# A change to a kernel

A Trainium2 kernel in raw Bass. Each change is traced through the code before it is run; then its result is given, and at the end why.

## The inputs

From the reference program:

~~~python
D_MODEL = 2048
BATCH = 1
SEQ = 256
DEPTH = 2
CHUNK = 64
N_MIXERS = 3
NORM_EPS = 1e-6
NEG = -1e30
D_FF = -(-8 * D_MODEL // (3 * 256)) * 256
CONV_WIDTH = 31
MLA_HEADS = D_MODEL // 128
Q_LORA_RANK = 512
KV_LORA_RANK = 512
QK_NOPE_DIM = 128
QK_ROPE_DIM = 64
V_HEAD_DIM = 128
MLA_ROPE_THETA = 10000.0
Q_BLOCK = 128
SWA_HEAD_DIM = 64
SWA_HEADS = D_MODEL // SWA_HEAD_DIM
SWA_KV_HEADS = SWA_HEADS // 8
WINDOW = 128
WINDOW_CHUNKS = WINDOW // CHUNK
SWA_ROPE_THETA = 150000.0
N_CONV_LAYERS = len(range(0, DEPTH, N_MIXERS))
N_MLA_LAYERS = len(range(1, DEPTH, N_MIXERS))
N_SWA_LAYERS = len(range(2, DEPTH, N_MIXERS))
kernel_name = 'hybrid_chunk_causal_conv_mla_swa_encoder'
~~~

The reference program's inputs, by name, type and shape:

~~~text
x: float32 [1, 256, 2048]
positions: int32 [1, 256]
attn_norm_g: float32 [2, 2048]
ffn_norm_g: float32 [2, 2048]
final_norm_g: float32 [2048]
conv_w_pw1: float32 [1, 2048, 4096]
conv_b_pw1: float32 [1, 4096]
conv_w_dw: float32 [1, 31, 2048]
conv_b_dw: float32 [1, 2048]
conv_ln_g: float32 [1, 2048]
conv_ln_b: float32 [1, 2048]
conv_w_pw2: float32 [1, 2048, 2048]
conv_b_pw2: float32 [1, 2048]
mla_w_dq: float32 [1, 2048, 512]
mla_q_norm_g: float32 [1, 512]
mla_w_uq: float32 [1, 512, 3072]
mla_w_dkv: float32 [1, 2048, 576]
mla_kv_norm_g: float32 [1, 512]
mla_w_ukv: float32 [1, 512, 4096]
mla_w_o: float32 [1, 2048, 2048]
swa_w_qkv: float32 [0, 2048, 2560]
swa_b_qkv: float32 [0, 2560]
swa_sinks: float32 [0, 32]
swa_w_o: float32 [0, 2048, 2048]
swa_b_o: float32 [0, 2048]
ffn_w_gate: float32 [2, 2048, 5632]
ffn_w_up: float32 [2, 2048, 5632]
ffn_w_down: float32 [2, 5632, 2048]
~~~

## The kernel

This version passes the check below. Parts that the changes do not touch are left out, as marked.

~~~python
from contextlib import ExitStack
import numpy as np
import concourse.bass as bass
from concourse import mybir
from concourse.alu_op_type import AluOpType as ALU
F32 = mybir.dt.float32
F32R = mybir.dt.float32r
I32 = mybir.dt.int32
ACT = mybir.ActivationFunctionType
AX = mybir.AxisListType
P = 128
D = 2048
S = 256
TT = S // P
KT = D // P
DFF = 5632
CH = 512
GK = 4
KG = KT // GK
# ... lines 20 to 24 left out
CC = D // CH
# ... lines 26 to 32 left out
WHOLE = 2
# ... lines 34 to 39 left out
LT = LORA // P
QH = NOPE + ROPE
# ... lines 42 to 87 left out
R_ATTN, R_FFN, R_LNG, R_LNB, R_BDW, R_QN, R_KVN = 0, 32, 64, 80, 96, 112, 116
R_ALL = 120
# ... lines 90 to 102 left out
def encoder(nc, x, positions, attn_norm_g, ffn_norm_g, final_norm_g, conv_w_pw1, conv_b_pw1, conv_w_dw,
# ... lines 104 to 106 left out
    with ctx:
        def sb(name, shape, dt=F32):
            return ctx.enter_context(nc.sbuf_tensor(name, shape, dt))
        def sem(name):
            return ctx.enter_context(nc.semaphore(name))
        resid = sb("resid", [P, TT, D])
        with nc.sbuf_tensor("s_hi", [P, 4, GK, P], F32R) as s_hi:
            with nc.sbuf_tensor("s_lo", [P, 4, GK, P], F32R) as s_lo:
                pass
        ytmp = sb("ytmp", [P, TT, D])
        x_hi = sb("x_hi", [P, KT, S], F32R)
        with nc.sbuf_tensor("x_f", [P, WHOLE * GK, S], F32) as x_f:
            pass
        x_lo = sb("x_lo", [P, KT, S], F32R)
        raw = sb("raw", [P, RING, GK * CH])
        w_hi = sb("w_hi", [P, RING, GK * CH], F32R)
        w_lo = sb("w_lo", [P, RING, GK * CH], F32R)
        with nc.sbuf_tensor("diag_last", [P, 2, PE_TAPS_LAST, P], F32) as diag_last:
# ... lines 125 to 128 left out
        scratch = sb("scratch", [P, 3584])
        ident = sb("ident", [P, P])
        tap_col = sb("tap_col", [P, TAPS, KT])
        vec_col = sb("vec_col", [P, R_ALL])
        bias1_col = sb("bias1_col", [P, 2 * KT])
# ... lines 134 to 141 left out
        rstd = sb("rstd", [P, 2])
        newton = sb("newton", [P, 2])
        bn = sb("bn", [P, TT, HALVES, 6])
        mv = sb("mv", [P, TT, 2])
        shift = sb("shift", [P, TT])
        nmax = sb("nmax", [P, 4])
        esum = sb("esum", [P, 4])
        erec = sb("erec", [P, 4])
        ps = ctx.enter_context(nc.psum_tensor("ps", [P, 8, 512], F32))
# ... lines 151 to 156 stand in the diff
        acc = scratch[:, o:o + CM * S].rearrange("p (m s) -> p m s", m=CM)
        glu_sig = scratch[:, o + CM * S:o + 2 * CM * S].rearrange("p (m s) -> p m s", m=CM)
        z_buf, z_sig, z_act = [scratch[:, 1024 * n:1024 * n + 1024].rearrange("p (b f) -> p b f", b=2)
                               for n in range(3)]
        ff_sig = scratch[:, 0:1024].rearrange("p (t f) -> p t f", t=TT)
        ff_h = scratch[:, 1024:2048].rearrange("p (t f) -> p t f", t=TT)
        x_sum = scratch[:, 0:2048].rearrange("p (k s) -> p k s", k=2 * GK)
        s_sum = ytmp[:, 1, :].rearrange("p (n k s) -> p n k s", n=4, k=GK)
        q1, q5, q167 = [scratch[:, 2048 + CH * n:2560 + CH * n] for n in range(3)]
        qT = scratch[:, 0:512].rearrange("p (a s) -> p a s", a=2)
        kT = scratch[:, 512:1024].rearrange("p (a s) -> p a s", a=2)
        v_sb = scratch[:, 1024:1536].rearrange("p (t f) -> p t f", t=TT)
        q_raw = scratch[:, 1536:1792]
        prob = scratch[:, 2048:2816].rearrange("p (a f) -> p a f", a=2)
        pT = scratch[:, 2816:3584].rearrange("p (a f) -> p a f", a=2)
        krT = ytmp[:, 1, 1024:1280]
        mask = ytmp[:, 1, 1280:1664]
        rope_a = ytmp[:, 0, 1024:1280]
        rope_b = ytmp[:, 0, 1280:1536]
        lat_junk = ytmp[:, 0, 1024:1536]
        swap = ytmp[:, 1, 1792:1920]
        twice = ytmp[0:ROPE, 0, 1536:1664]
        swap_twice = ytmp[0:ROPE, 0, 1664:1792]
        k_raw = ytmp[0:ROPE, 0, 1792:2048]
        rstd_rows = ytmp[:, 0, 1792:2048].rearrange("p (t c) -> p t c", t=TT)
        c_q = ytmp[:, :, 0:LORA]
        c_kv = ytmp[:, :, LORA:2 * LORA]
        out_t = out[0].rearrange("(t p) d -> p t d", p=P)
        def hi32(ap):
            return ap.bitcast(F32)
        x_in = [sem(f"x_in{t}") for t in range(TT)]
# ... lines 188 to 199 left out
        consts = sem("consts")
        vec_t = sem("vec_t")
        vec_done = sem("vec_done")
        chain = sem("chain")
        turn_ready = sem("turn_ready")
        rope_ready = sem("rope_ready")
        sq_act = sem("sq_act")
        rstd_ready = sem("rstd_ready")
# ... lines 208 to 215 stand in the diff
        glu_done = sem("glu_done")
        conv_step = sem("conv_step")
        diag_done = sem("diag_done")
        row_done = sem("row_done")
        conv_tr = sem("conv_tr")
        prod_done = sem("prod_done")
        prod_added = sem("prod_added")
# ... lines 223 to 275 left out
        def wait_lo(eng, g, i=None, per=0):
            if KG <= g < G_ADDED:
                eng.wait_ge(lo_added[g % RING], 16 * (g // KG if g % KG >= WHOLE else 1))
# ... lines 279 to 317 left out
        def _(sp):
# ... lines 319 to 330 left out
            x_t = x[0].rearrange("(t p) d -> p t d", p=P)
            for t in range(TT):
                sp.dma_start(resid[:, t, :], x_t[:, t, :]).then_inc(x_in[t], 16)
            w1 = conv_w_pw1[0].rearrange("(k p) (h n) -> p k h n", p=P, h=2)
            def pw1_loads(s):
                for j in range(KG):
# ... lines 337 to 342 left out
                    dst = raw[:, slot, :].rearrange("p (k h n) -> p k h n", k=GK, h=2)
# ... lines 344 to 361 left out
            def ffn_loads(l):
# ... lines 363 to 375 left out
                for n, w in ((0, wg), (1, wu)):
                    for j in range(KG):
                        f_load(KG * n + j, tile_rows(w, slice(GK * j, GK * j + GK), slice(0, CH)))
# ... lines 379 to 396 left out
            for j in range(KG):
                load(tile_rows(mla_w_dq[0], slice(GK * j, GK * j + GK), slice(0, CH)), G_DQ + j)
            for j in range(KG):
                load(tile_rows(mla_w_dkv[0], slice(GK * j, GK * j + GK), slice(0, CH)), G_DKV + j)
            load(tile_rows(mla_w_dkv[0], slice(0, KT), slice(LORA, LORA + ROPE)), G_KR, cols=ROPE, tiles=KT)
            def pair_loads(g, h, i=None, per=0, step=0):
# ... lines 403 to 405 left out
                dst = raw[:, slot, 0:LT * 2 * QH].rearrange("p (k n) -> p k n", k=LT)
                for part, r0, r1 in ((slice(0, 2 * NOPE), 0, NOPE), (slice(2 * NOPE, 2 * QH), NOPE, QH)):
                    for a in range(2):
                        col = base * (2 * QH) + 2 * QH * h + QH * a + r0
                        n0 = part.start + (r1 - r0) * a
                        sp.dma_start(dst[:, :, n0:n0 + r1 - r0], tile_rows(mla_w_uq[0], slice(0, LT), bass.ds(col, r1 - r0))
# ... lines 412 to 421 left out
            for t in range(TT):
                sp.wait_ge(rows_dve, t + 1)
                sp.dma_start(out_t[:, t, D // 2:], ytmp[:, t, D // 2:]).then_inc(stored, 16)
            sp.wait_ge(stored, 16 * 2 * TT)
        @block.gpsimd
        def _(pool):
            pool.memset(ident[:, :], 0.0).then_inc(consts, 1)
            pool.wait_ge(consts, 1)
# ... lines 430 to 435 stand in the diff
                slot = g % RING
                pool.wait_ge(neg_done, split_no(g) - SPLIT + 1)
                pool.dma_start(hi32(w_lo[:, slot, :]), raw[:, slot, :], accum_op=ALU.add).then_inc(lo_added[slot], 16)
            def conv_sums(s):
                u = s % 2
                both = acc[:, 2 * u:2 * u + 2, :].rearrange("p m s -> p (m s)")
                for n in range(1, PROD_TAPS[s]):
# ... lines 443 to 450 left out
            for s in range(HALVES):
                if s == HALVES - 1:
                    for j in range(WHOLE):
                        conv_low(G_PW2 + j)
                    conv_low(G_PW2 + WHOLE)
                else:
                    conv_low(G_PW1 + KG * (s + 1) + WHOLE)
# ... lines 458 to 469 left out
            pool.wait_ge(rstd_ready, RSTD[3])
            pool.wait_ge(prod_added, PROD_ADD[HALVES])
            half = ROPE // 2
            eye = ident[:, :].rearrange("p (h r) -> p h r", h=2)
            swap2 = swap.rearrange("p (h r) -> p h r", h=2)
            pool.tensor_scalar(swap2[:, :, 0:half], eye[:, :, half:ROPE], -1.0, None, ALU.mult).then_inc(swaps, 1)
            pool.tensor_copy(swap2[:, :, half:ROPE], eye[:, :, 0:half]).then_inc(swaps, 1)
            pool.wait_ge(swaps, 2)
            for n in range(2):
                pool.tensor_copy(twice[:, ROPE * n:ROPE * n + ROPE], ident[0:ROPE, 0:ROPE]).then_inc(swaps, 1)
# ... lines 480 to 486 left out
            for idx, (n, t) in enumerate(FINAL):
                pool.wait_ge(out_added, ADDED[5] + TT * CC * (FC - 1) + idx + 1)
                pool.tensor_tensor(ytmp[:, t, CH * n:CH * n + CH], resid[:, t, CH * n:CH * n + CH],
                                   row_bc[:, CH * n:CH * n + CH], ALU.mult).then_inc(scaled_g, 1)
        @block.scalar
        def _(act):
            for n, (dst, src) in enumerate(small_inputs()):
                act.dma_start(dst, src).then_inc(vec_in if n < VECS else small_in, 16)
            act.wait_ge(consts, 2)
            act.activation(esum[:, 0:1], ident[:, 0:1], ACT.Square).then_inc(warm, 1)
            act.wait_ge(warm, 1)
            def hi(g, i=None, per=0):
                slot = g % RING
                act.wait_ge(raw_in[slot], val(LANDED * (g // RING + 1), i, LANDED * per // RING))
                if G_DQ <= g < G_DQ + RING:
                    wait_f_used(act, 0, F_LAST + g - G_DQ)
                elif g >= KG and not in_float32(g - RING):
                    act.wait_ge(group_used, val(g - RING + 1, i, per))
                act.activation(w_hi[:, slot, :], raw[:, slot, :], ACT.Copy).then_inc(hi_done, 1)
            def hi_and_negative(g):
# ... lines 507 to 525 stand in the diff
                    if kk % 2 == 0:
                        act.wait_ge(x_tr, XT[norm] + k // 2 + 1)
                    act.activation(x_hi[:, k, :], ps[:, TBANK[norm][n] + kk // 2, S * (kk % 2):S * (kk % 2) + S],
                                   ACT.Copy, scale=vec_col[:, gain + k:gain + k + 1]).then_inc(xhi_done, 1)
            def norm(norm, gain, done=0):
                for n in range(done, CC):
# ... lines 532 to 541 stand in the diff
                for w in range(PE_TAPS_LAST):
                    act.activation(diag_last[:, mm, w, :], ident[:, :], ACT.Copy,
                                   scale=tap_col[:, w, KT - 2 + mm:KT - 1 + mm]).then_inc(diag_done, 1)
            def gate_sigmoid(s):
                u = s % 2
                act.wait_ge(group_used, G_PW1 + KG * s + KG)
                if s >= 2:
                    act.wait_ge(glu_done, 2 * (s - 1))
                for mm in range(2):
                    col = KT + 2 * s + mm
                    act.activation(glu_sig[:, 2 * u + mm, :], ps[:, 2 * u + 1, S * mm:S * mm + S], ACT.Sigmoid,
                                   bias=bias1_col[:, col:col + 1]).then_inc(glu_sig_done, 1)
            def products(s, n0, n1):
                u = s % 2
                for n in range(n0, min(n1, PROD_TAPS[s])):
# ... lines 557 to 563 left out
                    for mm in range(2):
                        m, tile = 2 * u + mm, 2 * s + mm
                        act.wait_ge(glu_done, tile + 1)
                        dst = acc[:, m, :] if n == 0 else prod_slot(s, n)[:, S * mm:S * mm + S]
                        act.activation(dst, vbuf[:, m, w:w + S], ACT.Copy, scale=tap_col[:, w, tile:tile + 1]
                                       ).then_inc(prod_done, 1)
            def rows_out(s):
                for t in range(TT):
# ... lines 572 to 574 left out
                    act.activation(ytmp[:, t, CH // 2 * s:CH // 2 * (s + 1)], ps[:, conv_bank(s) + t, 0:CH // 2],
                                   ACT.Copy).then_inc(row_done, 1)
# ... lines 577 to 589 left out
            act.wait_ge(rstd_ready, 2)
            for c in range(CC):
                if c == CC - 1:
                    act.wait_ge(row_done, TT * HALVES)
                act.activation(ytmp[:, 0, CH * c:CH * c + CH], ytmp[:, 0, CH * c:CH * c + CH], ACT.Identity,
                               bias=shift[:, 0:1], scale=rstd[:, 0:1]).then_inc(y_act, 1)
            def gain_and_sigmoid(b):
                act.wait_ge(x_tr, XT[1] + b + 1)
                if b >= 2:
                    act.wait_ge(z_act_done, b - 1)
                for kk in range(2):
                    k = 2 * b + kk
                    act.activation(z_buf[:, b % 2, S * kk:S * kk + S], ps[:, b, S * kk:S * kk + S], ACT.Identity,
                                   bias=vec_col[:, R_LNB + k:R_LNB + k + 1],
                                   scale=vec_col[:, R_LNG + k:R_LNG + k + 1]).then_inc(z_done, 1)
# ... lines 605 to 607 left out
            for b in range(KT // 2):
# ... lines 609 to 611 left out
                act.activation(x_hi[:, 2 * b:2 * b + 2, :].rearrange("p k s -> p (k s)"), z_act[:, b % 2, :],
                               ACT.Copy).then_inc(xhi_done, 2)
            def f_hi(l, q):
# ... lines 615 to 621 left out
                act.activation(f_w_tile(w_hi, l, q), f_raw_tile(l, q), ACT.Copy).then_inc(f_hi_done, 1)
# ... lines 623 to 627 left out
            act.wait_ge(xlo_done, norm_counts(1) + KT)
            act.dma_start(pos_i.bitcast(I32), positions[0:1, :].to_broadcast([P, S])).then_inc(pos_in, 16)
            square(0)
            def ffn(l):
                def gate_sig(c):
                    for t in range(TT):
# ... lines 634 to 637 left out
                        act.activation(ff_sig[:, t, :], ps[:, t, :], ACT.Sigmoid,
                                       scale=rstd[:, t:t + 1]).then_inc(ff_sig_done, 1)
                def hidden(c):
                    for b in range(2):
                        act.wait_ge(ff_tr, 2 * (FC * l + c) + b + 1)
                        act.activation(a_hi[:, 0, 2 * b:2 * b + 2, :].rearrange("p k s -> p (k s)"), ps[:, 4 + b, :],
                                       ACT.Copy).then_inc(ahi_done, 1)
# ... lines 645 to 649 left out
                act.wait_ge(rstd_ready, RSTD[(2, 5)[l]])
                act.wait_ge(s_sum_done, l + 1)
                act.activation(s_hi[:, :, :, :].rearrange("p n k s -> p (n k s)"), ytmp[:, 1, :],
                               ACT.Copy).then_inc(s_hi_done, 1)
                gate_sig(0)
                parts_hi(1, Q1, Q3, Q5)
                for c in range(1, FC):
                    parts_hi(c, D0, D1)
                    wait_f_used(act, l, f_pos(c, Q1))
                    act.activation(q1, ps[:, 0, :], ACT.Copy).then_inc(q1_done, 1)
                    hidden(c - 1)
                    wait_f_used(act, l, f_pos(c, Q5))
                    act.activation(q5, ps[:, 3, :], ACT.Copy).then_inc(q5_done, 1)
                    parts_hi(c, Q6, D2, Q7, D3, Q2, G2)
                    wait_f_used(act, l, f_pos(c, Q7))
                    act.activation(q167, ps[:, 1, :], ACT.Copy).then_inc(q167_done, 1)
# ... lines 666 to 687 left out
            def latent(which, bank):
                dst = c_q if which == 0 else c_kv
                act.wait_ge(rstd_ready, RSTD[3])
                act.activation(dst[:, 0, :], ps[:, bank, :], ACT.Square, scale=rstd[:, 0:1],
                               accum_out=stat[:, 0:1]).then_inc(sq_act, 1)
                act.wait_ge(rstd_ready, 5 + which)
                act.activation(dst[:, 0, :], ps[:, bank, :], ACT.Copy, scale=rcomb[:, 0:1]).then_inc(y_act, 1)
            def latent_hi(which, bank, gain):
                for k in range(LT):
                    if k % 2 == 0:
                        act.wait_ge(lat_tr, 2 * which + k // 2 + 1)
                    act.activation(a_hi[:, which, k, :], ps[:, bank + k // 2, S * (k % 2):S * (k % 2) + S], ACT.Copy,
                                   scale=vec_col[:, gain + k:gain + k + 1]).then_inc(ahi_done, 1)
# ... lines 701 to 712 left out
            def pair_project(g, h, i=None):
                hi(g + 3, i, 4)
                act.wait_ge(group_used, val(g + 1, i, 4))
                act.activation(qT.rearrange("p a s -> p (a s)"), ps[:, 0, :], ACT.Copy).then_inc(qk_done, 1)
                hi(g + 4, i, 4)
                act.wait_ge(group_used, val(g + 2, i, 4))
                act.activation(kT.rearrange("p a s -> p (a s)"), ps[:, 2, :], ACT.Copy).then_inc(qk_done, 1)
            def pair_out(h, i=None):
                for a in range(2):
                    act.wait_ge(prob_tr, val(2 * h + a + 1, i, 4))
                    act.activation(pT[:, a, :], ps[:, 6 + a, 0:3 * P], ACT.Copy).then_inc(pT_done, 1)
                for a in range(2):
                    act.wait_ge(pv_done, val(2 * h + a + 1, i, 4))
                    dst = x_hi[:, 2 * h + a, :] if i is None else \
                        x_hi[:, bass.ds(i * 4 + 2 * h + a, 1), :].rearrange("p k s -> p (k s)")
                    act.activation(dst, ps[:, 6 + a, 0:S], ACT.Copy).then_inc(xhi_done, 1)
# ... lines 729 to 750 left out
            for idx, (n, t) in enumerate(FINAL):
                act.wait_ge(out_added, ADDED[5] + TT * CC * (FC - 1) + idx + 1)
                act.wait_ge(sq_act, SQ[5] + idx)
                act.activation(ff_sig[:, t, :], resid[:, t, CH * n:CH * n + CH], ACT.Square,
                               accum_out=ssq[:, t, n:n + 1]).then_inc(sq_act, 1)
                if (n, t) in TILE_END:
                    act.wait_ge(scaled_g, idx + 1)
                    act.wait_ge(rstd_ready, RSTD[6] + t)
                    act.activation(ytmp[:, t, 0:D // 2], ytmp[:, t, 0:D // 2], ACT.Copy,
                                   scale=rstd[:, t:t + 1]).then_inc(rows_act, 1)
                    act.wait_ge(rows_act, t + 1)
                    act.dma_start(out_t[:, t, 0:D // 2], ytmp[:, t, 0:D // 2]).then_inc(stored, 16)
        @block.vector
        def _(dve):
# ... lines 765 to 769 left out
            def lo(g, i=None, per=0):
                dve.wait_ge(hi_done, val(split_no(g) + 1, i, per))
                dve.tensor_tensor(w_lo[:, g % RING, :], raw[:, g % RING, :], hi32(w_hi[:, g % RING, :]),
                                  ALU.subtract).then_inc(lo_dve, 1)
            def f_lo(l, q):
                dve.wait_ge(f_hi_done, F_ALL * l + q + 1)
                dve.tensor_tensor(f_w_tile(w_lo, l, q), f_raw_tile(l, q), hi32(f_w_tile(w_hi, l, q)),
                                  ALU.subtract).then_inc(f_lo_done, 1)
            def inv_sqrt(root=rstd, c=slice(0, TT)):
                link(dve.tensor_scalar(newton[:, c].bitcast(I32), stat[:, c].bitcast(I32), 1, None, ALU.logical_shift_right))
                link(dve.tensor_scalar(root[:, c].bitcast(I32), newton[:, c].bitcast(I32), -1.0, float(0x5F3759DF),
                                       ALU.mult, ALU.add))
                for step in range(3):
                    link(dve.scalar_tensor_tensor(newton[:, c], root[:, c], -0.5, root[:, c], ALU.mult, ALU.mult))
                    link(dve.tensor_tensor(newton[:, c], newton[:, c], stat[:, c], ALU.mult))
                    last = dve.scalar_tensor_tensor(root[:, c], newton[:, c], 1.5, root[:, c], ALU.add, ALU.mult)
# ... lines 786 to 788 left out
            def mean_square(n, width):
                dve.wait_ge(sq_act, n)
                link(dve.tensor_scalar(stat[:, :], stat[:, :], 1.0 / width, EPS, ALU.mult, ALU.add))
            def chunk_lo(norm, n, gain):
                for kk in range(GK):
                    k = GK * n + kk
                    if kk % 2 == 0:
                        dve.wait_ge(xhi_done, norm_counts(norm) + k + 2)
                    dve.scalar_tensor_tensor(x_lo[:, k, :], ps[:, TBANK[norm][n] + kk // 2, S * (kk % 2):S * (kk % 2) + S],
                                             vec_col[:, gain + k:gain + k + 1], hi32(x_hi[:, k, :]),
                                             ALU.mult, ALU.subtract).then_inc(xlo_done, 1)
            def square_sum(norm):
                link(dve.tensor_tensor_reduce(out=ytmp[:, 1, :], in0=resid[:, 1, :], in1=resid[:, 1, :], scale=1.0,
                                              scalar=0.0, op0=ALU.mult, op1=ALU.add, accum_out=stat[:, 1:2]))
                mean_square(SQ[norm], D)
                inv_sqrt().then_inc(rstd_ready, 1)
# ... lines 805 to 825 stand in the diff
                dve.wait_ge(vec_done, 3)
            def norm(norm, gain, done=0):
                for n in range(done, CC):
                    chunk_lo(norm, n, gain)
                dve.wait_ge(out_added, ADDED[norm])
                square_sum(norm)
# ... lines 832 to 839 stand in the diff
            def conv_half(s):
                u = s % 2
                dve.wait_ge(group_used, G_PW1 + KG * s + KG)
                for mm in range(2):
                    m, tile = 2 * u + mm, 2 * s + mm
                    dve.wait_ge(glu_sig_done, tile + 1)
                    dve.scalar_tensor_tensor(vbuf[:, m, HALO:], ps[:, 2 * u, S * mm:S * mm + S],
                                             bias1_col[:, tile:tile + 1], glu_sig[:, m, :],
                                             ALU.add, ALU.mult).then_inc(glu_done, 1)
                w0 = dve_tap0(s)
                bank = [ps[:, 6 + u, S * mm:S * mm + S] for mm in range(2)]
                for w in range(w0, TAPS):
                    for mm in range(2):
                        m, tile = 2 * u + mm, 2 * s + mm
                        if w == w0:
                            dve.wait_ge(glu_done, tile + 1)
                            dve.tensor_scalar(bank[mm], vbuf[:, m, w:w + S], tap_col[:, w, tile:tile + 1],
                                              vec_col[:, R_BDW + tile:R_BDW + tile + 1],
                                              ALU.mult, ALU.add).then_inc(conv_step, 1)
                            continue
                        dve.wait_ge(conv_step, DVE_STEP[s] + 2 * (w - w0) + mm - 1)
                        dve.scalar_tensor_tensor(bank[mm], vbuf[:, m, w:w + S], tap_col[:, w, tile:tile + 1],
                                                 bank[mm], ALU.mult, ALU.add).then_inc(conv_step, 1)
# ... lines 863 to 869 left out
            def row_stats(s):
                for t in range(TT):
                    if s < HALVES - 1:
                        dve.wait_ge(row_done, TT * s + t + 1)
                        src = ytmp[:, t, CH // 2 * s:CH // 2 * (s + 1)]
                    else:
                        dve.wait_ge(conv_tr, TT * s + t + 1)
                        src = ps[:, conv_bank(s) + t, 0:CH // 2]
# ... lines 878 to 888 left out
            dve.scalar_tensor_tensor(shift[:, :], mv[:, :, 0], -1.0, rstd[:, :], ALU.mult, ALU.mult).then_inc(rstd_ready, 1)
            for c in range(CC):
                if c == CC - 1:
                    dve.wait_ge(row_done, TT * HALVES)
                dve.tensor_scalar(ytmp[:, 1, CH * c:CH * c + CH], ytmp[:, 1, CH * c:CH * c + CH], mv[:, 1, 0:1],
                                  rstd[:, 1:2], ALU.subtract, ALU.mult).then_inc(y_dve, 1)
            def silu(b):
                dve.wait_ge(z_sig_done, b + 1)
                if b >= 2:
                    dve.wait_ge(xlo_done, norm_counts(1) + 2 * b - 2)
                dve.tensor_tensor(z_act[:, b % 2, :], z_buf[:, b % 2, :], z_sig[:, b % 2, :],
                                  ALU.mult).then_inc(z_act_done, 1)
            silu(0)
            for b in range(KT // 2):
                if b < KT // 2 - 1:
                    silu(b + 1)
                dve.wait_ge(xhi_done, norm_counts(1) + 2 * b + 2)
                dve.tensor_tensor(x_lo[:, 2 * b:2 * b + 2, :].rearrange("p k s -> p (k s)"), z_act[:, b % 2, :],
                                  hi32(x_hi[:, 2 * b:2 * b + 2, :]).rearrange("p k s -> p (k s)"),
                                  ALU.subtract).then_inc(xlo_done, 2)
            def rope_angle():
                dve.wait_ge(xlo_done, norm_counts(1) + KT)
# ... lines 911 to 923 left out
            def rope_reduced(quarter, dst, n):
# ... lines 925 to 929 left out
                dve.tensor_scalar(dst[:, :], frac, 3.1415925, -3.1415925, ALU.min, ALU.max).then_inc(turn_ready, 1)
# ... lines 931 to 972 left out
            def final_rows_and_norm():
                for idx, (n, t) in enumerate(FINAL):
# ... lines 975 to 978 left out
                    if (n, t) in TILE_END:
                        dve.wait_ge(sq_act, SQ[5] + idx + 1)
                        link(dve.tensor_reduce(stat[:, t:t + 1], ssq[:, t, :], AX.X, ALU.add))
                        link(dve.tensor_scalar(stat[:, t:t + 1], stat[:, t:t + 1], 1.0 / D, EPS, ALU.mult, ALU.add))
                        inv_sqrt(c=slice(t, t + 1)).then_inc(rstd_ready, 1)
                        dve.wait_ge(rstd_ready, RSTD[6] + t)
                        dve.wait_ge(scaled_g, idx + 1)
                        dve.tensor_scalar(ytmp[:, t, D // 2:], ytmp[:, t, D // 2:], rstd[:, t:t + 1], None,
                                          ALU.mult).then_inc(rows_dve, 1)
            def ffn(l):
                def hidden(c):
                    for b in range(2):
                        dve.wait_ge(ahi_done, AHI[l] + 2 * c + b + 1)
                        dve.tensor_tensor(a_lo[:, 0, 2 * b:2 * b + 2, :].rearrange("p k s -> p (k s)"), ps[:, 4 + b, :],
                                          hi32(a_hi[:, 0, 2 * b:2 * b + 2, :]).rearrange("p k s -> p (k s)"),
                                          ALU.subtract).then_inc(alo_done, 1)
                def gate_mul(c):
                    for t in range(TT):
                        dve.wait_ge(ff_sig_done, 2 * (FC * l + c) + t + 1)
                        dve.scalar_tensor_tensor(ff_h[:, t, :], ps[:, t, :], rstd[:, t:t + 1], ff_sig[:, t, :],
                                                 ALU.mult, ALU.mult).then_inc(ff_h_done, 1)
                def up_mul(c):
                    for t in range(TT):
# ... lines 1002 to 1006 left out
                        dve.scalar_tensor_tensor(ff_h[:, t, :], ps[:, 2 + t, :], rstd[:, t:t + 1], ff_h[:, t, :],
                                                 ALU.mult, ALU.mult).then_inc(ff_h_done, 1)
# ... lines 1009 to 1014 left out
                def x_sums():
# ... lines 1016 to 1018 left out
                    dve.wait_ge(xlo_done, norm_counts((2, 5)[l]) + 2 * GK)
# ... lines 1020 to 1024 left out
                def x_sums_lo():
                    dve.wait_ge(s_hi_done, l + 1)
                    dve.tensor_tensor(s_lo[:, :, :, :].rearrange("p n k s -> p (n k s)"), ytmp[:, 1, :],
                                      hi32(s_hi[:, :, :, :]).rearrange("p n k s -> p (n k s)"),
                                      ALU.subtract).then_inc(s_done, 1)
                def mix_q1_q6(c):
# ... lines 1031 to 1036 left out
                    dve.tensor_tensor(q5, q5, ps[:, 1, :], ALU.subtract).then_inc(mixed, 1)
                    dve.wait_ge(mixed, 4 * n + 2)
                    dve.tensor_tensor(ps[:, 2, :], ps[:, 2, :], q5, ALU.add).then_inc(mixed, 1)
                def mix_q7(c):
                    dve.wait_ge(q167_done, chunk_no(l, c) + 1)
                    dve.tensor_tensor(ps[:, 3, :], ps[:, 3, :], q167, ALU.subtract).then_inc(mixed, 1)
# ... lines 1043 to 1091 left out
            def latent(which, bank):
                dst = c_q if which == 0 else c_kv
# ... lines 1094 to 1098 left out
                dve.tensor_tensor(rcomb[:, :], rlat[:, :], rstd[:, :], ALU.mult).then_inc(rstd_ready, 1)
                dve.tensor_scalar(dst[:, 1, :], dst[:, 1, :], rlat[:, 1:2], None, ALU.mult).then_inc(y_dve, 1)
            def latent_lo(which, bank, gain):
                for k in range(LT):
                    if k % 2 == 0:
                        dve.wait_ge(ahi_done, 2 * FC + LT * which + k + 2)
                    dve.scalar_tensor_tensor(a_lo[:, which, k, :], ps[:, bank + k // 2, S * (k % 2):S * (k % 2) + S],
                                             vec_col[:, gain + k:gain + k + 1], hi32(a_hi[:, which, k, :]),
                                             ALU.mult, ALU.subtract).then_inc(alo_done, 1)
            dve.wait_ge(rstd_ready, RSTD[3])
# ... lines 1109 to 1120 left out
            dve.tensor_tensor(k_raw, ps[0:ROPE, 4, 0:S], rope_b[0:ROPE, :], ALU.mult).then_inc(kr_raw_done, 1)
# ... lines 1122 to 1129 left out
            def pair_raw(g, h, i=None):
# ... lines 1131 to 1133 left out
                dve.tensor_tensor(rope_a, q_raw, cosT[:, :], ALU.mult).then_inc(q_raw_done, 1)
# ... lines 1135 to 1139 left out
            def pair_out(h, i=None):
                for a in range(2):
                    dve.wait_ge(xhi_done, val(norm_counts(4) + 2 * h + a + 1, i, 4))
                    dst, high = (x_lo[:, 2 * h + a, :], x_hi[:, 2 * h + a, :]) if i is None else \
                        (x_lo[:, bass.ds(i * 4 + 2 * h + a, 1), :].rearrange("p k s -> p (k s)"),
                         x_hi[:, bass.ds(i * 4 + 2 * h + a, 1), :].rearrange("p k s -> p (k s)"))
                    dve.tensor_tensor(dst, ps[:, 6 + a, 0:S], hi32(high), ALU.subtract).then_inc(xlo_done, 1)
# ... lines 1147 to 1149 left out
            def pair_queries(h, i=None):
                dve.wait_ge(qr_swapped, val(h + 1, i, 2))
                dve.tensor_tensor(rope_b, ps[:, 1, S:2 * S], sinT[:, :], ALU.mult).then_inc(q_raw_done, 1)
# ... lines 1153 to 1156 left out
            def pair_softmax(h, i=None):
                for a in range(2):
                    dve.wait_ge(scored, val(2 * h + a + 1, i, 4))
                    dve.scalar_tensor_tensor(prob[:, a, :], ps[:, 4 + a, 0:3 * P], SM_SCALE, mask,
                                             ALU.mult, ALU.add).then_inc(prob_done, 1)
# ... lines 1162 to 1168 left out
                for a in range(2):
                    for q, (lo_, hi_) in enumerate(((0, P), (P, 3 * P))):
                        dve.tensor_scalar(prob[:, a, lo_:hi_], prob[:, a, lo_:hi_], erec[:, 2 * a + q:2 * a + q + 1],
                                          None, ALU.mult).then_inc(prob_done, 1)
# ... lines 1173 to 1194 left out
            norm(5, R_FFN + KT)
            ffn(1)
        @block.tensor
        def _(pe):
            def w_rows(tensor, slot, cols=CH):
                return tensor[:, slot, 0:(GK * CH // cols) * cols].rearrange("p (k n) -> p k n", n=cols)
            def product(dst, pairs, first, last, skip=False):
                for n, (lhsT, rhs) in enumerate(pairs):
                    ins = pe.matmul(dst, lhsT, rhs, start=first and n == 0, stop=last and n == len(pairs) - 1,
# ... lines 1204 to 1207 left out
            def token_group(g, i, per, j, dst, xh, xl, kt0, n_groups, x_count=None):
                wait_lo(pe, g, i, per)
                slot = g % RING
                wh, wl = w_rows(w_hi, slot), w_rows(w_lo, slot)
                for kk in range(GK):
                    if x_count is not None and kk % 2 == 0:
                        pe.wait_ge(xlo_done, x_count + kt0 + kk + 2)
                    for t in range(TT):
                        k = kt0 + kk
                        ins = product(dst[t],
# ... lines 1218 to 1235 stand in the diff
                    for kk in range(2):
                        for t in range(TT):
                            k = GK * n + 2 * b + kk
# ... lines 1239 to 1246 stand in the diff
                pe.transpose(ps[:, 6, 0:2 * KT], bias1_row, ident[0:2 * KT, 0:2 * KT])
                for q in range(4):
# ... lines 1249 to 1255 stand in the diff
                    if j == 1 and s >= 2:
                        conv_rows(s - 2)
                    g = G_PW1 + KG * s + j
                    if j < WHOLE:
                        pe.wait_ge(raw_in[g % RING], LANDED * (g // RING + 1))
                        w = w_rows(raw, g % RING)
                    else:
# ... lines 1263 to 1270 stand in the diff
                            bias_and_taps()
                    if s >= 2 and j == 0:
                        pe.wait_ge(glu_done, 2 * (s - 1))
                    for kk in range(GK):
                        k = GK * j + kk
                        for m in range(CM):
                            cols = slice(P * m, P * m + P)
                            if j < WHOLE:
                                pairs = [(w[:, kk, cols], x_f[:, k, :])]
                            else:
                                pairs = [(wh[:, kk, cols], x_hi[:, k, :]), (wh[:, kk, cols], x_lo[:, k, :]),
                                         (wl[:, kk, cols], x_hi[:, k, :])]
                            ins = product(ps[:, 2 * u + m // 2, S * (m % 2):S * (m % 2) + S], pairs,
                                          k == 0 and m % 2 == 0, k == KT - 1, skip=True)
                    ins.then_inc(group_used, 1)
            def conv_rows(s):
# ... lines 1287 to 1290 left out
                for t in range(TT):
                    for mm in range(2):
                        ins = pe.transpose(ps[:, conv_bank(s) + t, P * mm:P * mm + P], acc[:, 2 * u + mm, P * t:P * t + P],
                                           ident[:, :])
                    ins.then_inc(conv_tr, 1)
            def conv_rows_last():
# ... lines 1297 to 1306 left out
                for t in range(TT):
                    for mm in range(2):
                        ins = product(ps[:, conv_bank(s) + t, P * mm:P * mm + P],
                                      [(acc[:, 2 + mm, P * t:P * t + P], ident[:, :])], False, True, skip=True)
                    ins.then_inc(conv_tr, 1)
            for s in range(HALVES):
                channel_half(s)
# ... lines 1314 to 1320 stand in the diff
                        between()
                    token_group(g0 + j, None, 0, j, [ps[:, t, :] for t in range(TT)], x_hi, x_lo, GK * j, KG,
                                x_count=x_count)
                with pe.Fori(0, CC - 1) as i:
                    dst = [ps[:, bass.ds(i * TT + TT + t, 1), :].rearrange("p b n -> p (b n)") for t in range(TT)]
                    for j in range(KG):
                        token_group(g0 + KG + j, i, KG, j, dst, x_hi, x_lo, GK * j, KG)
            square(G_PW2, norm_counts(1))
            def ffn(l, x_count, added):
                def three_of(q, dst, lhs, first, last):
                    wh, wl = w_rows(w_hi, ring_slot(l, f_w(q))), w_rows(w_lo, ring_slot(l, f_w(q)))
                    for kk in range(GK):
                        ah, al = lhs(kk)
                        ins = product(ps[:, dst, :], three(ah, al, wh[:, kk, :], wl[:, kk, :]), first and kk == 0,
                                      last and kk == GK - 1, skip=True)
                    return ins
                def x_tile(j, t):
                    toks = slice(P * t, P * t + P)
                    return lambda kk: (x_hi[:, GK * j + kk, toks], x_lo[:, GK * j + kk, toks])
                def s_tile(n):
                    return lambda kk: (s_hi[:, n - 1, kk, :], s_lo[:, n - 1, kk, :])
                def first_half(part):
                    for j in range(KG):
# ... lines 1344 to 1346 left out
                        if part == 0:
                            pe.wait_ge(xlo_done, x_count + GK * (j + 1))
# ... lines 1349 to 1356 left out
                def strassen(c, p, dst, lhs, first=False):
                    wait_f_lo(pe, l, f_pos(c, p))
                    three_of(f_pos(c, p), dst, lhs, first, False).then_inc(f_used, 1)
# ... lines 1360 to 1366 left out
                def hidden(c):
                    pe.wait_ge(ff_h_done, 4 * (FC * l + c) + 4)
                    for b in range(2):
                        pe.wait_ge(out_added, added + TT * CC * (c - 1) + 5 + b)
                        for kk in range(2):
                            for t in range(TT):
                                m = 2 * b + kk
                                ins = pe.transpose(ps[:, 4 + b, S * kk + P * t:S * kk + P * t + P],
                                                   ff_h[:, t, P * m:P * m + P], ident[:, :])
# ... lines 1376 to 1435 left out
                def between(n):
                    if n == 3:
                        pe.wait_ge(xlo_done, norm_counts(3) + GK)
# ... lines 1439 to 1452 left out
            pe.wait_ge(xlo_done, norm_counts(3) + 2 * GK)
            for j in range(KG):
                if j == 1:
                    residual_transposes(3, 3, ADDED[3] - TT * CC)
                pe.wait_ge(xlo_done, norm_counts(3) + GK * (j + 1))
                token_group(G_DQ + j, None, 0, j, [ps[:, t, :] for t in range(TT)], x_hi, x_lo, GK * j, KG)
            for j in range(KG):
                token_group(G_DKV + j, None, 0, j, [ps[:, 2 + t, :] for t in range(TT)], x_hi, x_lo, GK * j, KG)
            def latent_transposes(src, bank):
                for b in range(2):
                    for kk in range(2):
                        for t in range(TT):
                            k = 2 * b + kk
# ... lines 1466 to 1473 stand in the diff
                ins = pe.matmul(ps[:, 7, P * t:P * t + P], rstd_rows[:, t, :], ident[:, :], start=True, stop=True)
            ins.then_inc(kr_twice, 1)
            wait_lo(pe, G_KR)
            wh, wl = w_rows(w_hi, G_KR % RING, ROPE), w_rows(w_lo, G_KR % RING, ROPE)
            for k in range(KT):
# ... lines 1479 to 1486 stand in the diff
                    pe.wait_ge(alo_done, 2 * FC + LT)
                wait_lo(pe, g, i, 4)
                wh, wl = w_rows(w_hi, g % RING, 2 * QH), w_rows(w_lo, g % RING, 2 * QH)
                for a in range(2):
                    for k in range(LT):
                        cols = slice(NOPE * a, NOPE * a + NOPE)
                        product(ps[:, 0, S * a:S * a + S],
# ... lines 1494 to 1526 left out
            def pair_out(h, i=None):
                pe.wait_ge(prob_done, val(7 * h + 7, i, 14))
                for a in range(2):
                    if not (h == 0 and i is None):
                        base = norm_counts(4) + 2 * h - 2 + a + 1
                        pe.wait_ge(xlo_done, val(base, i, 4))
                    for s in range(3):
                        ins = pe.transpose(ps[:, 6 + a, P * s:P * s + P], prob[:, a, KEYS[s]], ident[:, :])
# ... lines 1535 to 1574 left out
XT = {0: 0, 1: KT // 2, 2: KT, 3: 3 * KT // 2, 5: 2 * KT}
# ... lines 1576 to 1600 left out
~~~

## The check

Each version is built for the chip and then run in the instruction-level simulator with its race detector on. The run must end, and the outputs must be finite and agree with the reference within bounds. A version can fail by a data race, a semaphore race, a deadlock, NaN or inf, wrong values, a read of memory that it has not written, or a refusal by the build. The simulator fills memory that was never written with NaN and refuses most reads of bytes that still belong to an earlier tile.

## Change 1, to the kernel above

~~~diff
--- before.py
+++ after.py
@@ -151,6 +151,10 @@
         vec_row = scratch[0:R_ALL, 1024:1024 + P]
         bias1_row = scratch[0:2 * KT, 1024 + P:1024 + 2 * P]
         tap_row = scratch[0:4 * TAPS, 1024 + 2 * P:1024 + 6 * P].rearrange("p (q c) -> p q c", q=4)
+        ones = scratch[:, 2688:2688 + P]
+        diag_r = scratch[:, 2816:2816 + S].rearrange("p (t c) -> p t c", t=TT)
+        rstd_bc = scratch[:, 3072:3072 + S]
+        x_t = ytmp[:, :, :].rearrange("p t d -> p (t d)")
         ang, a_top, a_low, frac, turns, whole, pos_f, pos_i = [scratch[:, S * n:S * n + S] for n in range(8)]
         vbuf = scratch[:, 0:CM * (S + HALO)].rearrange("p (m s) -> p m s", m=CM)
         o = CM * (S + HALO)
@@ -208,8 +212,12 @@
         y_act = sem("y_act")
         y_dve = sem("y_dve")
         x_tr = sem("x_tr")
-        xf_act = sem("xf_act")
-        xf_dve = sem("xf_dve")
+        ones_done = sem("ones_done")
+        diag_r_done = sem("diag_r_done")
+        bc_ready = sem("bc_ready")
+        bc_done = sem("bc_done")
+        xf_done = sem("xf_done")
+        xt_done = sem("xt_done")
         xhi_done = sem("xhi_done")
         xlo_done = sem("xlo_done")
         glu_sig_done = sem("glu_sig_done")
@@ -430,6 +438,8 @@
             pool.affine_select(out=ident[:, :], in_=ident[:, :], compare_op=ALU.not_equal, fill=1.0, base=0,
                                pattern=[[-1, P]], channel_multiplier=1).then_inc(consts, 1)
             pool.wait_ge(consts, 2)
+            pool.memset(ones, 1.0).then_inc(ones_done, 1)
+            pool.wait_ge(ones_done, 1)
             for a in range(2):
                 pool.memset(qr_pad[ROPE * (1 - a):ROPE * (2 - a), a, :], 0.0).then_inc(qr_zero, 1)
             def conv_low(g):
@@ -507,19 +517,9 @@
                 slot = g % RING
                 hi(g)
                 act.activation(w_lo[:, slot, :], raw[:, slot, :], ACT.Copy, scale=-1.0).then_inc(neg_done, 1)
-            def first_norm(gain):
+            def first_squares():
                 act.wait_ge(x_in[0], 16)
                 act.activation(ytmp[:, 0, :], resid[:, 0, :], ACT.Square, accum_out=stat[:, 0:1]).then_inc(sq_act, 1)
-                act.wait_ge(rstd_ready, 1)
-                for n in range(CC):
-                    act.activation(ytmp[:, 0, CH * n:CH * n + CH], resid[:, 0, CH * n:CH * n + CH], ACT.Copy,
-                                   scale=rstd[:, 0:1]).then_inc(y_act, 1)
-                act.wait_ge(vec_done, 1)
-                for b in range(0, WHOLE * GK // 2, 2):
-                    act.wait_ge(x_tr, b + 1)
-                    for k in (2 * b, 2 * b + 1):
-                        act.activation(x_f[:, k, :], ps[:, b, S * (k % 2):S * (k % 2) + S], ACT.Copy,
-                                       scale=vec_col[:, gain + k:gain + k + 1]).then_inc(xf_act, 1)
             def chunk_hi(norm, n, gain):
                 for kk in range(GK):
                     k = GK * n + kk
@@ -532,10 +532,13 @@
                     chunk_hi(norm, n, gain)
                 act.wait_ge(out_added, ADDED[norm])
                 act.activation(ytmp[:, 0, :], resid[:, 0, :], ACT.Square, accum_out=stat[:, 0:1]).then_inc(sq_act, 1)
-            first_norm(R_ATTN)
+            first_squares()
             for j in range(WHOLE, KG):
-                chunk_hi(0, j, R_ATTN)
                 hi(G_PW1 + j)
+                for k in range(GK * j, GK * j + GK, 2):
+                    act.wait_ge(xt_done, k + 2 - WHOLE * GK)
+                    act.activation(x_hi[:, k:k + 2, :].rearrange("p k s -> p (k s)"), x_t[:, S * k:S * k + 2 * S],
+                                   ACT.Copy).then_inc(xhi_done, 2)
             act.dma_start(row_bc[:, :], conv_b_pw2[0:1, :].to_broadcast([P, D])).then_inc(bias2_in, 16)
             act.wait_ge(vec_done, 3)
             for mm in range(2):
@@ -805,21 +808,31 @@
             def first_norm(gain):
                 square_sum(0)
                 dve.wait_ge(rstd_ready, RSTD[0])
-                for n in range(CC):
-                    dve.tensor_scalar(ytmp[:, 1, CH * n:CH * n + CH], resid[:, 1, CH * n:CH * n + CH], rstd[:, 1:2],
-                                      None, ALU.mult).then_inc(y_dve, 1)
+                dve.wait_ge(consts, 2)
+                for t in range(TT):
+                    dve.tensor_scalar(diag_r[:, t, :], ident[:, :], rstd[:, t:t + 1], None, ALU.mult).then_inc(diag_r_done, 1)
                 dve.wait_ge(vec_t, 1)
                 dve.tensor_copy(vec_col[:, :], ps[:, 7, 0:R_ALL]).then_inc(vec_done, 1)
+                dve.wait_ge(bc_ready, 1)
+                dve.tensor_copy(rstd_bc, ps[:, 7, S:2 * S]).then_inc(bc_done, 1)
                 dve.wait_ge(vec_done, 1)
-                for b in range(1, WHOLE * GK // 2, 2):
-                    dve.wait_ge(x_tr, b + 1)
-                    for k in (2 * b, 2 * b + 1):
-                        dve.tensor_scalar(x_f[:, k, :], ps[:, b, S * (k % 2):S * (k % 2) + S],
-                                          vec_col[:, gain + k:gain + k + 1], None, ALU.mult).then_inc(xf_dve, 1)
+                dve.wait_ge(bc_done, 1)
+                def scaled(k, dst):
+                    dve.wait_ge(x_tr, k // 2 + 1)
+                    return dve.scalar_tensor_tensor(dst, ps[:, k // 2, S * (k % 2):S * (k % 2) + S],
+                                                    vec_col[:, gain + k:gain + k + 1], rstd_bc, ALU.mult, ALU.mult)
+                for k in range(WHOLE * GK):
+                    scaled(k, x_f[:, k, :]).then_inc(xf_done, 1)
+                dve.wait_ge(sq_act, 1)
                 for j in range(WHOLE, KG):
-                    chunk_lo(0, j, gain)
-                for j in range(WHOLE, KG):
+                    for k in range(GK * j, GK * j + GK):
+                        scaled(k, x_t[:, S * k:S * k + S]).then_inc(xt_done, 1)
                     lo(G_PW1 + j)
+                    for k in range(GK * j, GK * j + GK, 2):
+                        dve.wait_ge(xhi_done, k + 2 - WHOLE * GK)
+                        dve.tensor_tensor(x_lo[:, k:k + 2, :].rearrange("p k s -> p (k s)"), x_t[:, S * k:S * k + 2 * S],
+                                          hi32(x_hi[:, k:k + 2, :]).rearrange("p k s -> p (k s)"),
+                                          ALU.subtract).then_inc(xlo_done, 2)
                 dve.wait_ge(vec_t, 2)
                 dve.tensor_copy(bias1_col[:, :], ps[:, 6, 0:2 * KT]).then_inc(vec_done, 1)
                 dve.tensor_copy(tap_col[:, :, :].rearrange("p w t -> p (w t)"), ps[:, 7, 0:TAPS * KT]).then_inc(vec_done, 1)
@@ -832,8 +845,7 @@
             dve.wait_ge(x_in[1], 16)
             first_norm(R_ATTN)
             dve.wait_ge(bias2_in, 16)
-            dve.wait_ge(y_act, CC)
-            dve.wait_ge(y_dve, CC)
+            dve.wait_ge(x_tr, XT[1])
             for t in range(TT):
                 dve.tensor_tensor(resid[:, t, :], resid[:, t, :], row_bc[:, :], ALU.add).then_inc(out_added, 1)
             dve.memset(vbuf[:, :, 0:HALO], 0.0).then_inc(conv_step, 1)
@@ -1218,18 +1230,23 @@
                                       three(xh[:, k, P * t:P * t + P], xl[:, k, P * t:P * t + P], wh[:, kk, :], wl[:, kk, :]),
                                       j == 0 and kk == 0, j == n_groups - 1 and kk == GK - 1)
                 ins.then_inc(group_used, 1)
-            def transposes(n, y_count):
+            def transposes():
                 for b in range(KT // 2):
-                    if n == 0 and b == 7:
-                        pe.wait_ge(vec_done, 1)
                     if b % 2 == 0:
-                        pe.wait_ge(y_act, y_count + b // 2 + 1)
-                        pe.wait_ge(y_dve, y_count + b // 2 + 1)
+                        pe.wait_ge(y_act, b // 2 + 1)
+                        pe.wait_ge(y_dve, b // 2 + 1)
                     for kk in range(2):
                         for t in range(TT):
                             ins = pe.transpose(ps[:, b, S * kk + P * t:S * kk + P * t + P],
                                                ytmp[:, t, P * (2 * b + kk):P * (2 * b + kk) + P], ident[:, :])
                     ins.then_inc(x_tr, 1)
+            def first_transposes(b):
+                for t in range(TT):
+                    pe.wait_ge(x_in[t], 16)
+                    for kk in range(2):
+                        ins = pe.transpose(ps[:, b, S * kk + P * t:S * kk + P * t + P],
+                                           resid[:, t, P * (2 * b + kk):P * (2 * b + kk) + P], ident[:, :])
+                ins.then_inc(x_tr, 1)
             def residual_transposes(norm, n, added):
                 pe.wait_ge(out_added, added + TT * (n + 1))
                 for b in range(2):
@@ -1239,8 +1256,10 @@
                             ins = pe.transpose(ps[:, TBANK[norm][n] + b, S * kk + P * t:S * kk + P * t + P],
                                                resid[:, t, P * k:P * k + P], ident[:, :])
                     ins.then_inc(x_tr, 1)
+            pe.wait_ge(consts, 2)
+            for b in range(2):
+                first_transposes(b)
             pe.wait_ge(vec_in, 16 * VECS)
-            pe.wait_ge(consts, 2)
             pe.transpose(ps[:, 7, 0:R_ALL], vec_row, ident[0:R_ALL, 0:R_ALL]).then_inc(vec_t, 1)
             def bias_and_taps():
                 pe.wait_ge(small_in, 16 * SMALL)
@@ -1249,7 +1268,16 @@
                     ins = pe.transpose(ps[:, 7, 4 * TAPS * q:4 * TAPS * q + 4 * TAPS], tap_row[:, q, :],
                                        ident[0:4 * TAPS, 0:4 * TAPS])
                 ins.then_inc(vec_t, 1)
-            transposes(0, 0)
+            for b in range(2, KT // 2 - 1):
+                first_transposes(b)
+            pe.wait_ge(ones_done, 1)
+            for t in range(TT):
+                pe.wait_ge(diag_r_done, t + 1)
+                ins = pe.matmul(ps[:, 7, S + P * t:S + P * t + P], ones, diag_r[:, t, :], start=True, stop=True)
+            ins.then_inc(bc_ready, 1)
+            pe.wait_ge(vec_done, 1)
+            pe.wait_ge(bc_done, 1)
+            first_transposes(KT // 2 - 1)
             def channel_half(s):
                 u = s % 2
                 for j in range(KG):
@@ -1263,8 +1291,7 @@
                         wait_lo(pe, g)
                         wh, wl = w_rows(w_hi, g % RING), w_rows(w_lo, g % RING)
                     if s == 0 and j < WHOLE:
-                        pe.wait_ge(xf_act, GK // 2 * (j + 1))
-                        pe.wait_ge(xf_dve, GK // 2 * (j + 1))
+                        pe.wait_ge(xf_done, GK * (j + 1))
                     elif s == 0:
                         pe.wait_ge(xlo_done, GK * (j - WHOLE + 1))
                         if j == KG - 1:
@@ -1314,7 +1341,7 @@
             conv_rows(HALVES - 2)
             conv_rows_last()
             pe.wait_ge(row_done, TT * HALVES)
-            transposes(1, CC)
+            transposes()
             def square(g0, x_count, between=None):
                 for j in range(KG):
                     if between is not None and j == KG - 1:
@@ -1466,8 +1493,8 @@
                             ins = pe.transpose(ps[:, bank + b, S * kk + P * t:S * kk + P * t + P],
                                                src[:, t, P * k:P * k + P], ident[:, :])
                     ins.then_inc(lat_tr, 1)
-            pe.wait_ge(y_act, 2 * CC + 1)
-            pe.wait_ge(y_dve, 2 * CC + 1)
+            pe.wait_ge(y_act, CC + 1)
+            pe.wait_ge(y_dve, CC + 1)
             latent_transposes(c_q, 5)
             pe.wait_ge(kr_raw_done, 1)
             for t in range(TT):
@@ -1479,8 +1506,8 @@
                 ins = product(ps[0:ROPE, 4, 0:S], [(wh[:, k, :], x_hi[:, k, :]), (wh[:, k, :], x_lo[:, k, :]),
                                                    (wl[:, k, :], x_hi[:, k, :])], k == 0, k == KT - 1)
             ins.then_inc(group_used, 1)
-            pe.wait_ge(y_act, 2 * CC + 2)
-            pe.wait_ge(y_dve, 2 * CC + 2)
+            pe.wait_ge(y_act, CC + 2)
+            pe.wait_ge(y_dve, CC + 2)
             latent_transposes(c_kv, 2)
             def pair_project(g, h, i=None):
                 if h == 0 and i is None:
~~~

### Trace

1. Hunks in order.
- Views: `ones` scratch 2688:2816, `diag_r` 2816:3072, `rstd_bc` 3072:3328; `x_t` is all of `ytmp`, 4096 columns.
- Semaphores: `xf_act`, `xf_dve` go; `ones_done`, `diag_r_done`, `bc_ready`, `bc_done`, `xf_done`, `xt_done` come.
- Pool: memset of `ones`.
- ACT: `first_squares` keeps only the Square; the `vec_done` wait, four `y_act` increments and the `x_f` copies go.
- ACT loop: `hi`, then `x_hi` pairs copied from `x_t`.
- DVE `first_norm`: `diag_r`, `rstd_bc`, `scaled` into `x_f` and `x_t`, `x_lo` pairs.
- DVE bias add: waits on `x_tr` for `XT[1]`.
- PE: `transposes()` loses its arguments; `first_transposes` reads `resid`.
- PE: banks 0, 1 first; then banks 2 to 6, two matmuls into bank 7, bank 7 transposes.
- PE: `xf_done` wait; `y_act`, `y_dve` counts lowered by CC.

2. Scratch overlap at the start. `vec_row` is 1024:1152, `bias1_row` 1152:1280, `tap_row` 1280:1792. The new views cover 2688:3328, below 3584, disjoint from these and from each other. With `CM` = 4 (from `m // 2` over two banks) and a halo of 30, `vbuf` is 0:1144, `acc` 1144:2168, `glu_sig` 2168:3192. `glu_sig` overlaps all three new views. Can `gate_sigmoid` write over them early? Its first call waits for `group_used` >= `G_PW1 + KG`, raised by PE after `xlo_done` >= 8. The `x_lo` subtractions follow every `scaled` on the DVE queue and wait for `xhi_done`, which waits for `xt_done`; so all sixteen reads of `rstd_bc` are complete. The matmuls that read `ones` and `diag_r` precede that group, and the Trainium skill, PSUM — Partial Sum Buffer, states that matmuls start and complete in program order. The overlap is ordered.

3. `ones` and `diag_r`. The memset raises `ones_done`; PE has `pe.wait_ge(ones_done, 1)`. `diag_r[:, t, :]` is `ident` times `rstd[:, t]`, after `rstd_ready` and `consts` >= 2. Matmul t waits for `diag_r_done` >= t + 1. Output[m, n] = sum over p of 1 * ident[p, n] * rstd[p, t] = rstd[n, t], so column `128t + n` of `rstd_bc` holds the factor of token 128t + n on every partition. Both operands are fp32 SBUF, 128 by 128, the output 128 fp32 columns in one bank.

4. Bank 7, data. The vec transpose writes 0:120; the matmuls write 256:384 and 384:512. Each has `start=True`, which clears bits over the bank and not data, and neither accumulates. Columns 0:120 and 256:384 keep their values.

5. Bank 7, ordering. DVE runs `dve.wait_ge(vec_t, 1)` and then `tensor_copy(vec_col[:, :], ps[:, 7, 0:R_ALL])`. PE runs the two matmuls into `ps[:, 7, S + P * t:...]` after `ones_done` and `diag_r_done` only. Does anything order the copy against the matmuls? The copy waits only on the transpose. `pe.wait_ge(vec_done, 1)` stands after `ins.then_inc(bc_ready, 1)`, so after both matmuls. `dve.wait_ge(bc_ready, 1)` stands after the copy. `diag_r_done` is raised by instructions before the copy, so it releases the matmuls at the moment the copy is next on DVE. Neither direction has an edge. Both touch bank 7 on all 128 partitions, at columns 0:120 against 256:512. The Trainium skill, PSUM — Partial Sum Buffer, states that two engines on one bank and quadrant collide even at disjoint columns. The removed line `if n == 0 and b == 7: pe.wait_ge(vec_done, 1)` guarded every PE write of bank 7 before; the new matmuls come ahead of its replacement. This is an unordered PSUM bank conflict, missing its edge on every schedule. The timing is close as well: matmul 0 may start once `diag_r_done` is 1, and the copy follows one short DVE instruction later.

6. The rest of bank 7. The `rstd_bc` copy waits for `bc_ready` >= 1, attached to the last matmul. `first_transposes(7)` waits for `vec_done` >= 1 and `bc_done` >= 1. `scaled(14)` and `scaled(15)` wait for `x_tr` >= 8. `bias_and_taps` overwrites banks 6 and 7 after `xlo_done` >= 8 at j = 3, later than all `scaled` reads. `vec_done` >= 1 can only be met by the `vec_col` copy, since the other two increments wait for `vec_t` >= 2, raised later by PE.

7. `x_tr` counts. PE raises one per bank in order 0, 1, 2 to 6, 7: eight, equal to `XT[1]` = 8. `scaled(k)` reads bank k // 2 after `x_tr` >= k // 2 + 1: k = 0 needs 1, k = 7 needs 4, k = 15 needs 8. Layout: column `S * kk + P * t` holds tile 2b + kk, token block t, matching `S * (k % 2)` and `rstd_bc`. The bias add overwrites `resid` after `x_tr` >= 8, when all PE reads are done; ACT's Square read is covered by `sq_act` >= 1 in `first_norm`.

8. `channel_half(0)` writes banks 0 and 1 after `xf_done` >= 4: k = 0 to 3, the readers of those banks, are complete. At j = 1 it needs 8. The old counts were 2 + 2 per group, so 4 per group agrees.

9. `x_t` and aliasing. k = 8 to 15 write columns 2048:4096, which is `ytmp[:, 1, :]`. Its earlier writer is the `tensor_tensor_reduce` in `square_sum`, linked on `chain` before `rstd_ready`. `x_f` is allocated and freed between `x_hi` and `x_lo`, eight tiles long, so it lies over `x_lo[:, 0:8]`; the new writes touch `x_lo[:, 8:16]` only. `rows_out` later writes `ytmp` after PE work that follows `xlo_done` >= 8; its own waits are in left-out lines.

10. Pair counts. ACT, j = 2: k = 8 waits for `xt_done` >= 2, k = 10 for 4; j = 3: 6 and 8. Each raises `xhi_done` by 2, total 8, as `chunk_hi` gave for two chunks. DVE waits for `xhi_done` >= 2, 4, 6, 8 and raises `xlo_done` to 8; PE waits for 4, then 8. Cycle? ACT `hi(2)` needs a DMA; DVE `lo(2)` needs `hi_done`, issued before ACT's `xt_done` waits. `hi(3)` follows the copies of j = 2, which need only `scaled` 8 to 11, issued before `lo(2)`. PE's bank 7 step needs `bc_done`, raised before any `scaled`. The chain resolves.

11. Removed ACT wait on `vec_done` >= 1: ACT's next printed wait is `vec_done` >= 3, ahead of its later `vec_col` and `tap_col` reads. `y_act` and `y_dve` now start at the layer-norm loop: 1 to 4 for `transposes()`, then 5 and 6 for the latents, matching `CC + 1` and `CC + 2`. Other waits on them, if any, are in left-out lines.

12. Weighing. Values, counts and scratch reuse close. One fault stands: the `vec_col` copy out of bank 7 on DVE and the two broadcast matmuls into bank 7 on PE have no semaphore between them, because `pe.wait_ge(vec_done, 1)` comes after the matmuls. The bytes are disjoint, so the outcome depends on the detector tracking banks; a bank conflict is among the failures the check counts. The forecast is a data race on PSUM bank 7, met early in the first norm.

Verdict before the run: it fails with a data race (chance of passing: 20 in 100).

### Result

The version failed with a data race.

~~~text
PsumBankConflict: PSUM bank conflict (core 0): PE WRITE(ps) and the earlier DVE READ(ps) both use PSUM bank 7, partitions 0-31, and nothing orders them: the earlier instruction is DVE instruction #17 and engine PE is only synchronized with DVE instructions through #15.
Prior Instruction I-3641 : DVE TensorCopy wait:S[vec_t]>=1 out=[dt.float32@vec_col_set:[[120, 128], [1, 120]]] in=[dt.float32@ps_set+3584:[[4096, 128], [1, 120]]]  update:S[vec_done]++1
Current Instruction I-6884 :  PE Matmult wait:S[diag_r_done]>=1 out=[dt.float32@ps_set+3840:[[4096, 128], [1, 128]]] in=[dt.float32@scratch_set+2816:[[3584, 128], [1, 128]], dt.float32@scratch_set+2688:[[3584, 128], [1, 128]]] start_tensor_calc=True stop_tensor_calc=True tile_size=(128, 128) tile_position=(0, 0) 
~~~

## Trying a fix

Step 5 found this: DVE #17, the `vec_col` copy from bank 7, has no edge to the PE matmul writing offset 3840. That matmul waits for `diag_r_done` >= 1, hence DVE only through #15. The repair moves `pe.wait_ge(vec_done, 1)` ahead of both matmuls.

~~~diff
--- before.py
+++ after.py
@@ -1272,9 +1272,9 @@
                 first_transposes(b)
             pe.wait_ge(ones_done, 1)
+            pe.wait_ge(vec_done, 1)
             for t in range(TT):
                 pe.wait_ge(diag_r_done, t + 1)
                 ins = pe.matmul(ps[:, 7, S + P * t:S + P * t + P], ones, diag_r[:, t, :], start=True, stop=True)
             ins.then_inc(bc_ready, 1)
-            pe.wait_ge(vec_done, 1)
             pe.wait_ge(bc_done, 1)
             first_transposes(KT // 2 - 1)
~~~

The moved wait puts the `vec_col` copy before both matmuls and, by queue order, before the last transposes. It cannot deadlock: the copy needs only `vec_t` >= 1, raised earlier on PE, and `diag_r`, which waits for no matmul. No count changes. The remaining risk is a fault hidden behind this early stop, such as a wait on `y_act` in a left-out line or the rounding of the new scaling; the printed counts close, so passing is likely. Chance of passing: 84 in 100.

The patched version passed the check.

The run confirms that the wait on `vec_done`, placed ahead of both matmuls, removes the conflict and starts no deadlock; the patched version was not run on a chip. The patch cures the fault. It gives up only the overlap of the `vec_col` copy with the two broadcast matmuls. The forecast's guess about `y_act` waits in left-out lines met no failure. The two edits are one move and were tested together.

## Why change 1 failed

The rule comes from the Trainium skill, PSUM — Partial Sum Buffer: two engines on one bank and quadrant at once collide, even at disjoint columns. Before the change, `if n == 0 and b == 7: pe.wait_ge(vec_done, 1)` held the bank 7 transposes until the copy completed. A chip would be harmed where the two overlap: the same page reports status 1004 and wrong data for the reader, here `vec_col`.

The trace in hindsight. Step 5 decided it. Step 5 also says the removed wait "guarded every PE write of bank 7 before"; false, the `vec_row` transpose into bank 7 precedes it. It guarded the b = 7 transposes and later writes. Step 2 rested on a halo of 30 and a `vbuf` layout whose constants are left out; steps 9 and 11 named left-out waits. Step 2 also says the `x_lo` subtractions "follow every `scaled`"; false for j = 2, whose subtractions precede the `scaled` calls of j = 3. `xlo_done` >= 8 needs the last subtraction, which does follow them all, so its conclusion holds. The result settles step 12's doubt: the detector tracks banks, so columns 0:120 against 256:384 count as a conflict. The trace named no second fault, and the patched version showed none.

To carry over. When a change adds an access to a PSUM bank that another engine also uses in the same quadrant, check that waits, direct or through a chain, order one access after the completion of the other. Either order separates them if the data allow it; in the patch the PE write waits for the DVE read. Disjoint columns in one bank and quadrant do not separate them.
